# A change to a kernel

A Trainium2 kernel in Tile for eight cores. Each change is traced through the code before it is run; then its result is given, and at the end why.

## The inputs

From the reference program:

~~~python
D_MODEL = 1024
BATCH = 1
SEQ = 1024
DEPTH = 1
N_META = 16
GLA_HEADS = 4
GLA_DK = D_MODEL // 2
GLA_DV = D_MODEL
GLA_DKH = GLA_DK // GLA_HEADS
GLA_DVH = GLA_DV // GLA_HEADS
GLA_RANK = 16
GATE_TAU = 16.0
CHUNK = 64
META_PAD = CHUNK - N_META
CONF_CH = D_MODEL
CONF_K = 31
D_FF = 2816
FFN_K = 3
IN_WIDTHS = (GLA_DK, GLA_DK, GLA_DV, GLA_DV, GLA_RANK, 2 * CONF_CH, D_MODEL, D_MODEL)
N_IN = sum(IN_WIDTHS)
RMS_EPS = 1e-6
LN_EPS = 1e-5
kernel_name = "gla_conformer_gated_hybrid_block"
_drawn_inputs = setup_float32
def setup_float32(seed: int = 0) -> dict:
    key = jax.random.key(0)
    ks = jax.random.split(key, 24)
    nrm = lambda k, shape, s: jax.random.normal(k, shape, jnp.float32) * s
    return {
        "x": nrm(ks[0], (BATCH, SEQ, D_MODEL), 1.0),
        "meta_tokens": nrm(ks[1], (N_META, D_MODEL), 1.0),
        "norm_mix_g": 1.0 + nrm(ks[2], (DEPTH, D_MODEL), 0.02),
        "w_in": nrm(ks[3], (DEPTH, D_MODEL, N_IN), D_MODEL ** -0.5),
        "w_alpha_up": nrm(ks[4], (DEPTH, GLA_RANK, GLA_DK), GLA_RANK ** -0.5),
        "b_alpha": nrm(ks[5], (DEPTH, GLA_DK), 0.1),
        "gla_norm_g": 1.0 + nrm(ks[6], (DEPTH, GLA_DV), 0.02),
        "w_gla_o": nrm(ks[7], (DEPTH, GLA_DV, D_MODEL), GLA_DV ** -0.5),
        "conf_dw_w": nrm(ks[8], (DEPTH, CONF_K, CONF_CH), CONF_K ** -0.5),
        "conf_dw_b": nrm(ks[9], (DEPTH, CONF_CH), 0.02),
        "conf_ln_g": 1.0 + nrm(ks[10], (DEPTH, CONF_CH), 0.02),
        "conf_ln_b": nrm(ks[11], (DEPTH, CONF_CH), 0.02),
        "w_conf_o": nrm(ks[12], (DEPTH, CONF_CH, D_MODEL), CONF_CH ** -0.5),
        "w_out": nrm(ks[13], (DEPTH, D_MODEL, D_MODEL), D_MODEL ** -0.5),
        "norm_ffn_g": 1.0 + nrm(ks[14], (DEPTH, D_MODEL), 0.02),
        "w_up": nrm(ks[15], (DEPTH, D_MODEL, 2 * D_FF), D_MODEL ** -0.5),
        "ffn_dw_w": nrm(ks[16], (DEPTH, FFN_K, D_FF), FFN_K ** -0.5),
        "ffn_dw_b": nrm(ks[17], (DEPTH, D_FF), 0.02),
        "w_down": nrm(ks[18], (DEPTH, D_FF, D_MODEL), D_FF ** -0.5),
        "final_norm_g": 1.0 + nrm(ks[19], (D_MODEL,), 0.02),
    }
def setup_float32(seed=0):
    import zlib
    import numpy as np
    out = dict(_drawn_inputs(seed))
    spreads = {}
    factors = {'norm_mix_g': 3.497,
     'b_alpha': 3.729,
     'gla_norm_g': 8.0,
     'conf_dw_b': 19.407,
     'conf_ln_g': 59.064,
     'conf_ln_b': 64.0,
     'norm_ffn_g': 12.124,
     'ffn_dw_b': 16.78,
     'final_norm_g': 8.046}
    for name, (base, spread) in spreads.items():
        noise = np.random.default_rng([zlib.crc32(name.encode()), seed]).standard_normal(out[name].shape)
        drawn = base * np.exp(spread * noise) if base else spread * noise
        out[name] = __import__('jax').numpy.asarray(drawn.astype(out[name].dtype))
    for name, factor in factors.items():
        out[name] = (out[name] * factor).astype(out[name].dtype)
    return out
def setup_inputs():
    return {k: jnp.asarray(v).astype(jnp.bfloat16) for k, v in setup_float32(0).items()}
~~~

## The kernel

This version passes the check below. Parts that the changes do not touch are left out, as marked.

~~~python
import contextlib
import concourse.bass as bass
from concourse import mybir
BF = mybir.dt.bfloat16
F32 = mybir.dt.float32
AF = mybir.ActivationFunctionType
OP = mybir.AluOpType
PSUM = bass.MemoryType.PSUM
def input_shard_spec():
    return {
        "w_alpha_up": (None, None, ("core_a", "core_b")),
        "b_alpha": (None, ("core_a", "core_b")),
# ... lines 13 to 15 left out
def kernel(tc, ins, outs):
# ... lines 17 to 21 left out
    KT = 8
    L = 1040
    NT = 130
    HT = 65
    pid = nc.sync.partition_id()
    hd = nc.sync.snap(pid >> 1)
    def after(a, b, sync=False, why="order"):
        kind = mybir.DependencyClass.Sync if sync else mybir.DependencyClass.NoSync
        tc.add_manual_dep(a.ins, b.ins.name, mybir.DependencyInfo(kind, mybir.DependencyReason.DATA), reason=why)
    with contextlib.ExitStack() as es:
        const = es.enter_context(tc.tile_pool(name="const", bufs=1))
        work = es.enter_context(tc.tile_pool(name="work", bufs=2))
        wpool = es.enter_context(tc.tile_pool(name="wp", bufs=7))
        pmm = es.enter_context(tc.tile_pool(name="pmm", bufs=4, space=PSUM))
        ptp = es.enter_context(tc.tile_pool(name="ptp", bufs=2, space=PSUM))
        pacc = es.enter_context(tc.tile_pool(name="pacc", bufs=2, space=PSUM))
        dram = es.enter_context(tc.tile_pool(name="dram", bufs=1, space=bass.MemoryType.DRAM))
        def ps_mm(shape, name="mm"):
            return pmm.tile(shape, F32, tag="mm", name=name)
# ... lines 41 to 43 left out
        wtp = const.tile([128, 8, KT, 128], BF, name="wtp", tag="wtp")
# ... lines 45 to 51 left out
        ldx(0)
        ldx(1)
        ldx(2)
        wa = const.tile([128, KT, 32], BF, name="wa")
        nc.vector.memset(wa[:], 0.0)
        nc.sync.dma_start(out=wa[:, :, 0:16], in_=w_in[:, 3072:3088].rearrange("(k p) c -> p k c", p=128))
        wk = tp_w(0, hd * 128 + 512)
        ldx(3)
        wq = tp_w(1, hd * 128)
        ldx(4)
        ldx(5)
        wv = tp_w(2, pid * 128 + 1024)
        ldx(6)
        ldx(7)
        wc2 = tp_w(3, pid * 128 + 3088 + 1024)
        wc1 = tp_w(4, pid * 128 + 3088)
        wgc = tp_w(5, pid * 128 + 6160)
        wr = tp_w(6, pid * 128 + 2048)
        wgg = tp_w(7, pid * 128 + 5136)
        ident = const.tile([128, 128], BF, name="ident")
        nc.gpsimd.memset(ident[:], 1.0)
        nc.gpsimd.affine_select(out=ident[:], in_=ident[:], compare_op=OP.is_equal, fill=0.0, base=0,
                                pattern=[[-1, 128]], channel_multiplier=1)
        mhalf = const.tile([128, 8], F32, name="mhalf")
        nc.gpsimd.memset(mhalf[:], -0.5)
        eps6 = const.tile([128, 1], F32, name="eps6")
        nc.gpsimd.memset(eps6[:], 1e-6)
        one1 = const.tile([128, 1], F32, name="one1")
        nc.gpsimd.memset(one1[:], 1.0)
        wup = const.tile([128, 128], BF, name="wup")
        nc.vector.memset(wup[:], 0.0)
        for g in range(4):
            nc.gpsimd.dma_start(out=wup[32 * g:32 * g + 16, :], in_=ins["w_alpha_up"][0])
        vec2 = const.tile([2, 128], BF, name="vec2")
        nc.gpsimd.dma_start(out=vec2[0:1, :], in_=ins["b_alpha"][:, :])
        nc.gpsimd.dma_start(out=vec2[1:2, :], in_=ins["conf_dw_b"][:, :])
        tri = const.tile([128, 128], BF, name="tri")
        nc.gpsimd.memset(tri[:], 1.0)
        nc.gpsimd.affine_select(out=tri[:], in_=tri[:], compare_op=OP.is_ge, fill=0.0, base=0,
                                pattern=[[1, 128]], channel_multiplier=-1)
        nc.gpsimd.memset(tri[0:64, 64:128], 0.0)
        resm = const.tile([128, L], BF, name="resm")
        nc.vector.memset(resm[:], 1.0)
        nc.vector.memset(resm[:, 0:1], 0.0)
        nc.vector.memset(resm[:, 16::64], 0.0)
        ones = const.tile([128, 128], BF, name="ones")
        nc.vector.memset(ones[:], 1.0)
        cwj = const.tile([36, 4, 128], BF, name="cwj")
        nc.vector.memset(cwj[:], 0.0)
        for s in range(4):
            nc.gpsimd.dma_start(out=cwj[5 - s:36 - s, s, :], in_=ins["conf_dw_w"][0])
        vecs = const.tile([128, 128], BF, name="vecs")
        nc.vector.memset(vecs[:], 0.0)
        r0 = 0
        for nm, rows in (("gla_norm_g", 8), ("conf_ln_g", 8), ("conf_ln_b", 8),
                         ("norm_ffn_g", 8), ("ffn_dw_w", 66), ("ffn_dw_b", 22)):
            src = ins[nm]
            if nm == "ffn_dw_w":
                src = src[0].rearrange("k (m p) -> (k m) p", p=128)
            else:
                src = src[0].rearrange("(m p) -> m p", p=128)
            nc.gpsimd.dma_start(out=vecs[r0:r0 + rows, :], in_=src)
            r0 += rows
        hal = dram.tile([16, 1024], BF, name="hal")
        nc.gpsimd.dma_start(out=hal[0:2, :], in_=ins["meta_tokens"][14:16, :])
        nc.gpsimd.dma_start(out=hal[2:16, :].rearrange("(j t) d -> j t d", t=2),
                            in_=x[0:896, :].rearrange("(j q) d -> j q d", q=128)[:, 126:128, :])
        pre6 = nc.scalar.preload_act_table_set("natural_log_exp_and_others")
        wz = const.tile([128, 512], BF, name="wz", tag="aS")
        nc.vector.memset(wz[:], 0.0)
        wzp = ps_mm([128, 512], name="wzp")
        for i in range(9):
            nc.tensor.matmul(wzp[:], lhsT=wz[:, 0:128], rhs=wz[:], start=True, stop=True)
        pv0 = ptp.tile([128, 8], BF, tag="tp", name="pv0")
        nc.tensor.transpose(pv0[:], vec0[:], ident[0:8, 0:8])
        gmix = const.tile([128, 8], F32, name="gmix")
        nc.vector.tensor_copy(gmix[:], pv0[:])
        pv2 = ptp.tile([128, 2], BF, tag="tp", name="pv2")
        nc.tensor.transpose(pv2[:], vec2[:], ident[0:2, 0:2])
        v2T = const.tile([128, 2], F32, name="v2T")
# ... lines 132 to 175 stand in the diff
        qS = const.tile([128, L], BF, name="qS")
        aS = const.tile([128, L], BF, name="aS", tag="aS")
        gS = const.tile([128, L], F32, name="gS")
        bS = const.tile([128, L], F32, name="bS")
        Eq = const.tile([128, L], BF, name="Eq")
        Ek = const.tile([128, L], BF, name="Ek")
        bm = const.tile([128, 17], F32, name="bm")
        bl = const.tile([128, 17], F32, name="bl")
        T16 = 1.0 / 16.0
        def proj(w, c0, n):
            p = ps_mm([128, 512])
            for k in range(KT):
# ... lines 188 to 200 stand in the diff
            ab = work.tile([128, 400], F32, name="ab")
            nc.scalar.activation(ab[:, 0:n], pz[:, 0:n], AF.Abs, bias=balpha)
            after(nc.scalar.activation(ab[:, 0:n], ab[:, 0:n], AF.Exp, scale=-1.0), pre6)
            nc.scalar.activation(ab[:, 0:n], ab[:, 0:n], AF.Ln, bias=one1[:])
            nc.vector.tensor_sub(gS[:, c0:c0 + n], gS[:, c0:c0 + n], ab[:, 0:n])
            nc.vector.tensor_tensor_scan(out=bS[:, c0:c0 + n], data0=resm[:, c0:c0 + n], data1=gS[:, c0:c0 + n], initial=0.0,
                                         op0=OP.mult, op1=OP.add)
            ca, cb = CH[pi]
            e0 = c0
            if pi == 0:
                nc.gpsimd.tensor_copy(bm[:, 0:1], bS[:, 7:8])
                nc.gpsimd.tensor_copy(bl[:, 0:1], bS[:, 15:16])
                ca, e0 = 1, 16
            nch = cb - ca
            nc.gpsimd.tensor_copy(bm[:, ca:cb], bS[:, e0 + 31:e0 + 64 * nch:64])
# ... lines 216 to 234 stand in the diff
        exps.append(nc.scalar.activation(fs[:, 0:16], fs[:, 0:16], AF.Exp, scale=T16))
        pre18 = nc.scalar.preload_act_table_set("silu_and_others")
        for e in exps:
            after(pre18, e)
        def act18(*a, **kw):
# ... lines 240 to 260 stand in the diff
                c0, n = cols(i)
                nc.tensor.transpose(p[0:n, i - a, :], kS[:, c0:c0 + n], ident[:])
            nc.scalar.copy(kT[0:nn, a:b, :], p[0:nn, 0:b - a, :])
            p = ps_mm([128, 4, 128])
            for i in range(a, b):
                c0, n = cols(i)
# ... lines 267 to 278 stand in the diff
                for j in range(4):
                    i = 1 + 4 * grp + j
                    if 2 * i - 1 + half < 16:
                        nc.tensor.matmul(p[:, j, :], lhsT=kT[64 * half:64 * half + 64, i, :],
                                         rhs=v_sb[64 * half:64 * half + 64, i, :], start=True, stop=True)
# ... lines 284 to 311 stand in the diff
        nc.vector.tensor_copy(vT[:], pv[:])
        ggla = vT[:, 0:8]
        lng = vT[:, 8:16]
        lnb = vT[:, 16:24]
        gffn = vT[:, 24:32]
        fw = vT[:, 32:98].rearrange("p (k m) -> p k m", k=3)
        fb = vT[:, 98:120]
        snd = [const.tile([128, 8, w * NT], BF, name=f"snd{i}") for i, w in enumerate((1, 2, 2))]
        rcv = [const.tile([128, 8, w * NT], BF, name=f"rcv{i}") for i, w in enumerate((1, 2, 2))]
        def a2a(rcv, snd, name):
            with tc.collective(replica_groups=groups, shared_outs=[rcv[:]], sems=1, stream=name) as cc:
# ... lines 323 to 330 stand in the diff
                if pi == 0:
# ... lines 332 to 338 stand in the diff
            for i, rho in enumerate(rhos):
                for d in range(9):
                    for g in range(4):
                        nc.tensor.matmul(p[32 * g:32 * g + 32, 256 * i:256 * i + 260 - lo], lhsT=Wd[:, g, 4 * d + 3 - rho, :],
                                         rhs=Y[:, g, lo + d:260 + d], start=(d == 0), stop=(d == 8))
            for i, rho in enumerate(rhos):
                o = 256 * i
                if lo == 3:
                    nc.scalar.activation(snd[0][:, 0, rho - 2:rho - 1], p[:, 0:1], AF.Identity, bias=cbias)
                    o = 1
                nc.scalar.activation(snd[0][:, :, 2 + rho:NT:4], p[:, o:o + 256].rearrange("p (s t) -> p s t", t=32),
                                     AF.Identity, bias=cbias)
        nc.vector.tensor_copy(snd[0][:, 1:8, 0:2], snd[0][:, 0:7, 128:130])
        a2a(rcv[0], snd[0], "x0")
        gate_proj(wr, snd[1], NT, AF.Silu, 1.0)
        for (a, b) in ((0, 1), (1, 5), (5, 9)):
            p = ps_mm([128, 4, 128])
            for i in range(a, b):
                c0, n = cols(i)
                nc.tensor.matmul(p[:, i - a, 0:n], lhsT=v_sb[0:n, i, :], rhs=scT[0:n, i, 0:n], start=(i == a), stop=(i == 0),
                                 skip_group_check=True)
                if i > 0:
                    for half in (0, 1):
                        c = 1 + 2 * (i - 1) + half
                        nc.tensor.matmul(p[:, i - a, 64 * half:64 * half + 64], lhsT=Sp[:, c, :],
                                         rhs=qS[:, c0 + 64 * half:c0 + 64 * half + 64], start=False, stop=(i == b - 1 and half == 1),
                                         skip_group_check=True)
            if a == 0:
                nc.vector.tensor_copy(snd[1][:, 0, 0:2], p[:, 0, 14:16])
            else:
# ... lines 369 to 376 stand in the diff
                for j in range(2):
                    for n_, k in enumerate(ks):
                        nc.tensor.matmul(p[:, j, h:h + 1], lhsT=sq[:, k, HT * j:HT * j + HT], rhs=ones[:, 0:1],
                                         start=(n_ == 0), stop=(n_ == len(ks) - 1))
            st = work.tile([HT, 2, G], F32, name="st")
# ... lines 382 to 399 stand in the diff
            nc.tensor.matmul(p[:], lhsT=ones[:], rhs=crv[:, k, :], start=(k == 0), stop=(k == KT - 1))
        mu = work.tile([128, NT], F32, name="mu")
        nc.vector.tensor_scalar(out=mu[:], in0=p[:], scalar1=1.0 / 1024, scalar2=None, op0=OP.mult)
        cc_ = const.tile([128, KT, NT], BF, name="cc_", tag="Ek")
        nc.vector.tensor_tensor(out=cc_[:], in0=crv, in1=mu[:].unsqueeze(1).to_broadcast([128, KT, NT]), op=OP.subtract)
# ... lines 405 to 418 stand in the diff
            i = nc.sync.dma_start(out=dst.rearrange("p (k c) -> p k c", k=kt), in_=src.rearrange("(k p) c -> p k c", p=128))
            if len(wdma) >= 2:
                after(i, wdma[-2], sync=True, why="pace")
            wdma.append(i)
        def mat1024(src, name, tile=None):
            parts = []
            for h in range(2):
                t = tile[:, 4096 * h:4096 * h + 4096] if tile is not None else wpool.tile([128, 4096], BF, tag="w", name=f"{name}{h}")[:]
                wload(t, src[:, 512 * h:512 * h + 512], 8, 512)
                parts.append(t.rearrange("p (k c) -> p k c", k=8))
            return lambda m, k: parts[m // 4][:, k, 128 * (m % 4):128 * (m % 4) + 128]
        xo = const.tile([128, 1024], BF, name="xo")
        xh = const.tile([2, 1024], BF, name="xh", tag="mx")
        nc.sync.dma_start(out=xo[:], in_=x[bass.ds(pid * 128, 128), :])
        nc.sync.dma_start(out=xh[:], in_=hal[bass.ds(pid * 2, 2), :])
        gfin = const.tile([128, 1024], BF, name="gfin")
        nc.sync.dma_start(out=gfin[:], in_=ins["final_norm_g"].rearrange("(o d) -> o d", o=1).to_broadcast([128, 1024]))
        wco = mat1024(ins["w_conf_o"][0], "wco")
        wo_t = const.tile([128, 8192], BF, name="wo_t", tag="big")
        wo = mat1024(ins["w_gla_o"][0], "wo", wo_t)
        wout = mat1024(ins["w_out"][0], "wout")
        wu = ins["w_up"][0]
        wups = []
        pair = None
        for j in range(11):
            if 3 <= j < 7:
                if j % 2 == 1:
                    pair = const.tile([128, 8192], BF, name=f"wu{j}", tag=("uT" if j == 5 else "wtp"))
                t = pair[:, 4096 * ((j - 1) % 2):4096 * ((j - 1) % 2) + 4096]
            else:
                t = wpool.tile([128, 4096], BF, tag="w", name=f"wu{j}")[:]
            wload(t[:, 0:2048], wu[:, 256 * j:256 * j + 256], 8, 256)
            wload(t[:, 2048:4096], wu[:, 2816 + 256 * j:2816 + 256 * j + 256], 8, 256)
            wups.append(t.rearrange("p (h k c) -> p h k c", h=2, k=8))
        wd = ins["w_down"][0]
        wds = []
        for j in range(6):
            kts = 4 if j < 5 else 2
            t = wpool.tile([128, 4096], BF, tag="w", name=f"wd{j}")[:]
            wload(t[:, 0:1024 * kts], wd[512 * j:512 * j + 128 * kts, :], kts, 1024)
            wds.append(t.rearrange("p (k c) -> p k c", k=4))
        hT = const.tile([128, KT, NT], BF, name="hT")
        pt = ptp.tile([128, 8, 128], BF, tag="tp", name="pt")
        pt2 = ptp.tile([128, 8, 2], BF, tag="tp", name="pt2")
        for k in range(KT):
            nc.tensor.transpose(pt[:, k, :], xo[:, 128 * k:128 * k + 128], ident[:])
            nc.tensor.transpose(pt2[:, k, :], xh[:, 128 * k:128 * k + 128], ident[0:2, 0:2])
        nc.vector.tensor_copy(hT[:, :, 2:NT], pt[:])
        nc.vector.tensor_copy(hT[:, :, 0:2], pt2[:])
        MG = ((0, 3), (3, 6), (6, 8))
        def big(w, rhs, evac):
            for (a, b) in MG:
                p = ps_mm([128, 3, NT])
                for m in range(a, b):
# ... lines 473 to 495 stand in the diff
            nc.vector.tensor_add(mg[:, a:b, :], mg[:, a:b, :], t[:, 0:b - a, :])
        big(wo, z, ev_gla)
        h1 = const.tile([128, KT, NT], BF, name="h1", tag="qS")
        sq3 = work.tile([128, KT, NT], BF, name="sq")
        def ev_out(a, b, p):
            nc.vector.scalar_tensor_tensor(out=h1[:, a:b, :], in0=p, scalar=0.5, in1=hT[:, a:b, :], op0=OP.mult, op1=OP.add)
# ... lines 502 to 508 stand in the diff
                                           op0=OP.mult, op1=OP.mult)
        act = const.tile([128, 22, 128], BF, name="act", tag="Wd")
        for j in range(11):
            w = wups[j]
            for mm in range(2):
                m = 2 * j + mm
                p = ps_mm([128, 2, NT])
                for h in range(2):
                    for k in range(KT):
                        nc.tensor.matmul(p[:, h, :], lhsT=w[:, h, k, 128 * mm:128 * mm + 128], rhs=u2[:, k, :],
                                         start=(k == 0), stop=(k == KT - 1))
                t = work.tile([128, 128], F32, name="fft", bufs=3)
                nc.scalar.activation(t[:], p[:, 0, 2:130], AF.Identity, scale=fw[:, 2, m:m + 1], bias=fb[:, m:m + 1])
                nc.vector.scalar_tensor_tensor(out=t[:], in0=p[:, 0, 1:129], scalar=fw[:, 1, m:m + 1], in1=t[:], op0=OP.mult, op1=OP.add)
                nc.vector.scalar_tensor_tensor(out=t[:], in0=p[:, 0, 0:128], scalar=fw[:, 0, m:m + 1], in1=t[:], op0=OP.mult, op1=OP.add)
                sl = work.tile([128, 128], BF, name="ffs", bufs=3)
                act18(sl[:], t[:], AF.Silu)
                nc.vector.tensor_mul(act[:, m, :], sl[:], p[:, 1, 2:130])
        po = [pacc.tile([128, 512], F32, tag="acc", name=f"po{h}") for h in range(2)]
        for j in range(6):
            kts = 4 if j < 5 else 2
            w = wds[j]
            for kk in range(kts):
                m = 4 * j + kk
                for h in range(2):
                    nc.tensor.matmul(po[h][:], lhsT=act[:, m, :], rhs=w[:, kk, 512 * h:512 * h + 512], start=(m == 0), stop=False,
                                     skip_group_check=True)
        for k in range(KT):
            nc.tensor.matmul(po[k // 4][:, 128 * (k % 4):128 * (k % 4) + 128], lhsT=h1[:, k, 2:NT], rhs=ident[:], start=False, stop=True,
                             skip_group_check=True)
        sf = work.tile([128, 2], F32, name="sf")
        for h in range(2):
            junk = work.tile([128, 1024], BF, name="junk", bufs=1)
            nc.scalar.activation(junk[:, 0:512], po[h][:], AF.Square, accum_out=sf[:, h:h + 1])
        sf1 = work.tile([128, 1], F32, name="sf1")
        nc.vector.tensor_add(sf1[:], sf[:, 0:1], sf[:, 1:2])
        nc.vector.tensor_scalar(out=sf1[:], in0=sf1[:], scalar1=1.0 / 1024, scalar2=1e-6, op0=OP.mult, op1=OP.add)
        rf = work.tile([128, 1], F32, name="rf")
        nc.gpsimd.tensor_tensor(out=rf[:], in0=sf1[:], in1=mhalf[:, 0:1], op=OP.pow)
        fin = const.tile([128, 1024], BF, name="fin", tag="kT")
        for h in range(2):
            nc.vector.scalar_tensor_tensor(out=fin[:, 512 * h:512 * h + 512], in0=po[h][:], scalar=rf[:], in1=gfin[:, 512 * h:512 * h + 512],
                                           op0=OP.mult, op1=OP.mult)
        every = const.tile([128, 8, 1024], BF, name="every", tag="big")
        with tc.collective(replica_groups=groups, shared_outs=[every[:]], sems=1, stream="out") as cc:
            (rsem,) = cc.sems
            inc = cc.remote_dma_broadcast_einops(every[:], fin[:], remote_sem=rsem, repeat="R p f -> S p R f")
            cc.wait_inc(rsem, inc, acquire=[every[:]])
        nc.sync.dma_start(out=out[0].rearrange("(r p) d -> p r d", p=128), in_=every[:])
~~~

## The check

Each version is built for the chip and then run in the instruction-level simulator with its race detector on. The run must end, and the outputs must be finite and agree with the reference within bounds. A version can fail by a data race, a semaphore race, a deadlock, NaN or inf, wrong values, a read of memory that it has not written, or a refusal by the build. The simulator fills memory that was never written with NaN and refuses most reads of bytes that still belong to an earlier tile. Tile gives a tile its slot at its first write; tiles of one tag take their slots in the order in which the code first writes them, while other ready work may be reordered; a deadlock over slots is found when the kernel is built.

## Change 1, to the kernel above

~~~diff
--- before.py
+++ after.py
@@ -132,44 +132,28 @@
         nc.vector.tensor_copy(v2T[:], pv2[:])
         balpha = v2T[:, 0:1]
         cbias = v2T[:, 1:2]
-        m32 = const.tile([128, 32], BF, name="m32")
-        nc.vector.tensor_add(m32[:], ident[:, 0:32], ident[:, 32:64])
-        nc.vector.tensor_add(m32[:], m32[:], ident[:, 64:96])
-        nc.vector.tensor_add(m32[:], m32[:], ident[:, 96:128])
-        nc.vector.tensor_scalar(out=m32[:], in0=m32[:], scalar1=0.5, scalar2=None, op0=OP.mult)
-        cwg = const.tile([36, 4, 4, 32], BF, name="cwg")
-        nc.gpsimd.tensor_copy(cwg[:], cwj[:].rearrange("q s (g c) -> q g s c", g=4))
-        pw = ptp.tile([128, 4, 36], BF, tag="tp", name="pw")
-        for g in range(4):
-            nc.tensor.transpose(pw[:, g, :], cwg[:, g, :, :].rearrange("q s c -> q (s c)"), ident[0:36, 0:36])
-        wsc = const.tile([128, 4, 36], BF, name="wsc")
-        nc.vector.tensor_copy(wsc[:], pw[:])
-        Wd = const.tile([128, 4, 36, 32], BF, name="Wd", tag="Wd")
-        for g in range(4):
-            nc.gpsimd.tensor_tensor(out=Wd[:, g], in0=wsc[:, g, :].unsqueeze(2).to_broadcast([128, 36, 32]),
-                                    in1=m32[:].unsqueeze(1).to_broadcast([128, 36, 32]), op=OP.mult)
         uT = const.tile([128, KT, L], BF, name="uT", tag="uT")
-        sqs = []
-        for i in range(9):
+        def xtile(i):
             src = meta_sb[:] if i == 0 else x_sb[:, i - 1, :]
             n = 16 if i == 0 else 128
             c0 = 0 if i == 0 else 16 + 128 * (i - 1)
-            ss = work.tile([128, 1], F32, name="ss", bufs=3)
-            junk = work.tile([128, 1024], BF, name="junk", bufs=1)
-            a = nc.scalar.activation(junk[0:n, :], src, AF.Square, accum_out=ss[0:n, :])
-            after(a, pre6)
-            rs = work.tile([128, 1], F32, name="rs", bufs=3)
-            after(nc.scalar.activation(rs[0:n, :], ss[0:n, :], AF.Ln, scale=1.0 / 1024, bias=eps6[0:n, :]), pre6)
-            after(nc.scalar.activation(rs[0:n, :], rs[0:n, :], AF.Exp, scale=-0.5), pre6)
-            xd = work.tile([128, 128], BF, name="xd", bufs=3)
-            nc.vector.tensor_scalar(out=xd[0:n, 0:n], in0=ident[0:n, 0:n], scalar1=rs[0:n, :], scalar2=None, op0=OP.mult)
-            for h in range(2):
-                pt = (ptp, pacc)[h].tile([128, 4, 128], F32, tag=("tp", "acc")[h], name="pt")
-                for k in range(4):
-                    nc.tensor.matmul(pt[:, k, 0:n], lhsT=src[:, 512 * h + 128 * k:512 * h + 128 * k + 128], rhs=xd[0:n, 0:n],
-                                     start=True, stop=True)
-                nc.vector.tensor_tensor(out=uT[:, 4 * h:4 * h + 4, c0:c0 + n], in0=pt[:, :, 0:n],
-                                        in1=gmix[:, 4 * h:4 * h + 4].unsqueeze(2).to_broadcast([128, 4, n]), op=OP.mult)
+            with tc.high_priority():
+                ss = work.tile([128, 1], F32, name="ss", bufs=3)
+                junk = work.tile([128, 1024], BF, name="junk", bufs=1)
+                a = nc.scalar.activation(junk[0:n, :], src, AF.Square, accum_out=ss[0:n, :])
+                after(a, pre6)
+                rs = work.tile([128, 1], F32, name="rs", bufs=3)
+                after(nc.scalar.activation(rs[0:n, :], ss[0:n, :], AF.Ln, scale=1.0 / 1024, bias=eps6[0:n, :]), pre6)
+                after(nc.scalar.activation(rs[0:n, :], rs[0:n, :], AF.Exp, scale=-0.5), pre6)
+                xd = work.tile([128, 128], BF, name="xd", bufs=3)
+                nc.vector.tensor_scalar(out=xd[0:n, 0:n], in0=ident[0:n, 0:n], scalar1=rs[0:n, :], scalar2=None, op0=OP.mult)
+                for h in range(2):
+                    pt = (ptp, pacc)[h].tile([128, 4, 128], F32, tag=("tp", "acc")[h], name="pt")
+                    for k in range(4):
+                        nc.tensor.matmul(pt[:, k, 0:n], lhsT=src[:, 512 * h + 128 * k:512 * h + 128 * k + 128], rhs=xd[0:n, 0:n],
+                                         start=True, stop=True)
+                    nc.vector.tensor_tensor(out=uT[:, 4 * h:4 * h + 4, c0:c0 + n], in0=pt[:, :, 0:n],
+                                            in1=gmix[:, 4 * h:4 * h + 4].unsqueeze(2).to_broadcast([128, 4, n]), op=OP.mult)
         PIECES = [(0, 400), (400, 384), (784, 256)]
         CH = [(0, 7), (7, 13), (13, 17)]
         kS = const.tile([128, L], BF, name="kS")
@@ -188,13 +172,16 @@
                 nc.tensor.matmul(p[:, 0:n], lhsT=w[:, k, :], rhs=uT[:, k, c0:c0 + n], start=(k == 0), stop=(k == KT - 1))
             return p
         exps = []
-        for pi, (c0, n) in enumerate(PIECES):
+        def alpha(pi):
+            c0, n = PIECES[pi]
             p = ps_mm([128, 512])
             for r in range(2):
                 for g in range(4):
                     nc.tensor.matmul(p[32 * g:32 * g + 32, 0:n], lhsT=wa[:, 4 * r + g, :], rhs=uT[:, 4 * r + g, c0:c0 + n],
                                      start=(r == 0), stop=(r == 1))
-            nc.vector.tensor_copy(aS[:, c0:c0 + n], p[:, 0:n])
+            nc.scalar.copy(aS[:, c0:c0 + n], p[:, 0:n])
+        def decay(pi):
+            c0, n = PIECES[pi]
             pz = ps_mm([128, 512])
             nc.tensor.matmul(pz[:, 0:n], lhsT=wup[:], rhs=aS[:, c0:c0 + n], start=True, stop=True)
             nc.vector.tensor_scalar(out=gS[:, c0:c0 + n], in0=pz[:, 0:n], scalar1=balpha, scalar2=0.0, op0=OP.add, op1=OP.min)
@@ -216,19 +203,56 @@
             nc.gpsimd.tensor_copy(bl[:, ca:cb], bS[:, e0 + 63:e0 + 64 * nch:64])
             eS = gS
             if pi == 0:
-                nc.vector.tensor_scalar(out=eS[:, 0:16], in0=bS[:, 0:16], scalar1=bm[:, 0:1], scalar2=None, op0=OP.subtract)
+                nc.vector.tensor_scalar(out=eS[:, 0:16], in0=bS[:, 0:16], scalar1=bS[:, 7:8], scalar2=None, op0=OP.subtract)
             nc.vector.tensor_tensor(out=eS[:, e0:c0 + n].rearrange("p (c t) -> p c t", t=64),
                                     in0=bS[:, e0:c0 + n].rearrange("p (c t) -> p c t", t=64),
-                                    in1=bm[:, ca:cb].unsqueeze(2).to_broadcast([128, nch, 64]), op=OP.subtract)
+                                    in1=bS[:, e0 + 31:e0 + 64 * nch:64].unsqueeze(2).to_broadcast([128, nch, 64]), op=OP.subtract)
             nc.vector.tensor_scalar(out=eS[:, c0:c0 + n], in0=eS[:, c0:c0 + n], scalar1=640.0, scalar2=-640.0, op0=OP.min, op1=OP.max)
             exps.append(nc.scalar.activation(Eq[:, c0:c0 + n], eS[:, c0:c0 + n], AF.Exp, scale=T16))
             exps.append(nc.scalar.activation(Ek[:, c0:c0 + n], eS[:, c0:c0 + n], AF.Exp, scale=-T16))
+        def keys(pi):
+            c0, n = PIECES[pi]
             p = proj(wk, c0, n)
             nc.scalar.copy(kS[:, c0:c0 + n], p[:, 0:n])
+            nc.vector.tensor_mul(kS[:, c0:c0 + n], kS[:, c0:c0 + n], Ek[:, c0:c0 + n])
+        def queries(pi):
+            c0, n = PIECES[pi]
             p = proj(wq, c0, n)
             nc.scalar.mul(qS[:, c0:c0 + n], p[:, 0:n], 128 ** -0.5)
-            nc.vector.tensor_mul(kS[:, c0:c0 + n], kS[:, c0:c0 + n], Ek[:, c0:c0 + n])
             nc.vector.tensor_mul(qS[:, c0:c0 + n], qS[:, c0:c0 + n], Eq[:, c0:c0 + n])
+        v_sb = const.tile([128, 9, 128], BF, name="v_sb")
+        def values(a, b):
+            p = ps_mm([128, 4, 128])
+            for i in range(a, b):
+                n = 16 if i == 0 else 128
+                c0 = 0 if i == 0 else 16 + 128 * (i - 1)
+                for k in range(KT):
+                    nc.tensor.matmul(p[0:n, i - a, :], lhsT=uT[:, k, c0:c0 + n], rhs=wv[:, k, :], start=(k == 0), stop=(k == KT - 1))
+            nn = 16 if a == 0 else 128
+            nc.scalar.copy(v_sb[0:nn, a:b, :], p[0:nn, 0:b - a, :])
+        sched = es.enter_context(contextlib.ExitStack())
+        sched.enter_context(tc.manual_schedule(engines={mybir.EngineType.PE}))
+        for i in range(5):
+            xtile(i)
+        alpha(0)
+        xtile(5)
+        decay(0)
+        keys(0)
+        xtile(6)
+        queries(0)
+        alpha(1)
+        xtile(7)
+        decay(1)
+        keys(1)
+        xtile(8)
+        queries(1)
+        alpha(2)
+        values(0, 1)
+        values(1, 5)
+        decay(2)
+        keys(2)
+        queries(2)
+        values(5, 9)
         fs = const.tile([128, 17], F32, name="fs")
         nc.gpsimd.tensor_sub(fs[:], bl[:], bm[:])
         nc.gpsimd.tensor_add(fs[:, 0:16], fs[:, 0:16], bm[:, 1:17])
@@ -240,21 +264,27 @@
             i = nc.scalar.activation(*a, **kw)
             after(i, pre18)
             return i
-        v_sb = const.tile([128, 9, 128], BF, name="v_sb")
-        for (a, b) in ((0, 1), (1, 5), (5, 9)):
-            p = ps_mm([128, 4, 128])
-            for i in range(a, b):
-                n = 16 if i == 0 else 128
-                c0 = 0 if i == 0 else 16 + 128 * (i - 1)
-                for k in range(KT):
-                    nc.tensor.matmul(p[0:n, i - a, :], lhsT=uT[:, k, c0:c0 + n], rhs=wv[:, k, :], start=(k == 0), stop=(k == KT - 1))
-            nn = 16 if a == 0 else 128
-            nc.vector.tensor_copy(v_sb[0:nn, a:b, :], p[0:nn, 0:b - a, :])
+        m32 = const.tile([128, 32], BF, name="m32")
+        nc.vector.tensor_add(m32[:], ident[:, 0:32], ident[:, 32:64])
+        nc.vector.tensor_add(m32[:], m32[:], ident[:, 64:96])
+        nc.vector.tensor_add(m32[:], m32[:], ident[:, 96:128])
+        nc.vector.tensor_scalar(out=m32[:], in0=m32[:], scalar1=0.5, scalar2=None, op0=OP.mult)
+        cwg = const.tile([36, 4, 4, 32], BF, name="cwg")
+        nc.gpsimd.tensor_copy(cwg[:], cwj[:].rearrange("q s (g c) -> q g s c", g=4))
+        pw = ptp.tile([128, 4, 36], BF, tag="tp", name="pw")
+        for g in range(4):
+            nc.tensor.transpose(pw[:, g, :], cwg[:, g, :, :].rearrange("q s c -> q (s c)"), ident[0:36, 0:36])
+        wsc = const.tile([128, 4, 36], BF, name="wsc")
+        nc.vector.tensor_copy(wsc[:], pw[:])
+        Wd = const.tile([128, 4, 36, 32], BF, name="Wd", tag="Wd")
+        for g in range(4):
+            nc.gpsimd.tensor_tensor(out=Wd[:, g], in0=wsc[:, g, :].unsqueeze(2).to_broadcast([128, 36, 32]),
+                                    in1=m32[:].unsqueeze(1).to_broadcast([128, 36, 32]), op=OP.mult)
         def cols(i):
             return (0, 16) if i == 0 else (16 + 128 * (i - 1), 128)
         kT = const.tile([128, 9, 128], BF, name="kT")
         scT = const.tile([128, 9, 128], BF, name="scT")
-        for (a, b) in ((0, 1), (1, 4), (4, 7), (7, 9)):
+        def scores(a, b):
             nn = 16 if a == 0 else 128
             p = ptp.tile([128, 4, 128], BF, tag="tp", name="kTp")
             for i in range(a, b):
@@ -267,12 +297,29 @@
                 nc.tensor.matmul(p[0:n, i - a, 0:n], lhsT=kS[:, c0:c0 + n], rhs=qS[:, c0:c0 + n], start=True, stop=True)
             nc.vector.tensor_tensor(out=scT[0:nn, a:b, 0:nn], in0=p[0:nn, 0:b - a, 0:nn],
                                     in1=tri[0:nn, 0:nn].unsqueeze(1).to_broadcast([nn, b - a, nn]), op=OP.mult)
-        p0 = ps_mm([128, 128], name="kv0")
-        nc.tensor.matmul(p0[:], lhsT=kT[0:16, 0, :], rhs=v_sb[0:16, 0, :], start=True, stop=True)
-        W = work.tile([128, 128], F32, name="W", bufs=3)
-        nc.vector.tensor_copy(W[:], p0[:])
+        th = const.tile([128, 4, 260], BF, name="th", tag="th")
+        Y = const.tile([128, 4, 268], BF, name="Y")
+        nc.vector.memset(Y[:, :, 0:8], 0.0)
+        def proj4(w, g):
+            p = ps_mm([128, 512])
+            for k in range(KT):
+                for s in range(4):
+                    nc.tensor.matmul(p[32 * s:32 * s + 32, 0:260], lhsT=w[:, k, 32 * g:32 * g + 32], rhs=uT[:, k, s:L:4],
+                                     start=(k == 0), stop=(k == KT - 1))
+            return p
+        def gated(g):
+            p2 = proj4(wc2, g)
+            act18(th[:, g, :], p2[:, 0:260], AF.Tanh, scale=0.5)
+            p1 = proj4(wc1, g)
+            nc.vector.scalar_tensor_tensor(out=Y[:, g, 8:268], in0=th[:, g, :], scalar=1.0, in1=p1[:, 0:260], op0=OP.add, op1=OP.mult)
         Sp = const.tile([128, 17, 128], BF, name="Sp")
-        for grp in (0, 1):
+        Wst = [None]
+        def state0():
+            p0 = ps_mm([128, 128], name="kv0")
+            nc.tensor.matmul(p0[:], lhsT=kT[0:16, 0, :], rhs=v_sb[0:16, 0, :], start=True, stop=True)
+            Wst[0] = work.tile([128, 128], F32, name="W", bufs=3)
+            nc.vector.tensor_copy(Wst[0][:], p0[:])
+        def states(grp):
             kv = []
             for half in (0, 1):
                 p = pacc.tile([128, 4, 128], F32, tag="acc", name="kv")
@@ -284,28 +331,25 @@
                 kv.append(p)
             for j in range(4):
                 for half in (0, 1):
+                    W = Wst[0]
                     c = 2 * (1 + 4 * grp + j) - 1 + half
                     nc.scalar.activation(Sp[:, c, :], W[:], AF.Copy, scale=fs[:, c - 1:c])
                     if c < 16:
                         W2 = work.tile([128, 128], F32, name="W", bufs=3)
                         nc.vector.scalar_tensor_tensor(out=W2[:], in0=W[:], scalar=fs[:, c - 1:c], in1=kv[half][:, j, :],
                                                        op0=OP.mult, op1=OP.add)
-                        W = W2
-        th = const.tile([128, 4, 260], BF, name="th", tag="th")
-        Y = const.tile([128, 4, 268], BF, name="Y")
-        nc.vector.memset(Y[:, :, 0:8], 0.0)
-        def proj4(w, g):
-            p = ps_mm([128, 512])
-            for k in range(KT):
-                for s in range(4):
-                    nc.tensor.matmul(p[32 * s:32 * s + 32, 0:260], lhsT=w[:, k, 32 * g:32 * g + 32], rhs=uT[:, k, s:L:4],
-                                     start=(k == 0), stop=(k == KT - 1))
-            return p
-        for g in range(4):
-            p2 = proj4(wc2, g)
-            act18(th[:, g, :], p2[:, 0:260], AF.Tanh, scale=0.5)
-            p1 = proj4(wc1, g)
-            nc.vector.scalar_tensor_tensor(out=Y[:, g, 8:268], in0=th[:, g, :], scalar=1.0, in1=p1[:, 0:260], op0=OP.add, op1=OP.mult)
+                        Wst[0] = W2
+        gated(0)
+        gated(1)
+        scores(0, 1)
+        scores(1, 4)
+        scores(4, 7)
+        gated(2)
+        scores(7, 9)
+        state0()
+        states(0)
+        gated(3)
+        states(1)
         pv = ptp.tile([128, 128], BF, tag="tp", name="pv")
         nc.tensor.transpose(pv[:], vecs[:], ident[:])
         vT = const.tile([128, 128], F32, name="vT")
@@ -323,8 +367,9 @@
                 (rsem,) = cc.sems
                 inc = cc.remote_dma_broadcast_einops(rcv[:], snd[:], remote_sem=rsem, rearrange="R p S f -> S p R f")
                 cc.wait_inc(rsem, inc, acquire=[rcv[:]])
-        def gate_proj(w, dst, o, func, scale):
-            for pi, (c0, n) in enumerate(((14, 386), (400, 384), (784, 256))):
+        def gate_proj(w, dst, o, func, scale, pieces=(0, 1, 2)):
+            for pi in pieces:
+                c0, n = ((14, 386), (400, 384), (784, 256))[pi]
                 p = proj(w, c0, n)
                 a, b = ((0, 3), (3, 6), (6, 8))[pi]
                 lo = 0
@@ -332,7 +377,8 @@
                     act18(dst[:, 0, o:o + 2], p[:, 0:2], func, scale=scale)
                     lo = 2
                 act18(dst[:, a:b, o + 2:o + NT], p[:, lo:n].rearrange("p (s t) -> p s t", t=128), func, scale=scale)
-            nc.vector.tensor_copy(dst[:, 1:8, o:o + 2], dst[:, 0:7, o + 128:o + 130])
+            if 2 in pieces:
+                nc.vector.tensor_copy(dst[:, 1:8, o:o + 2], dst[:, 0:7, o + 128:o + 130])
         for rhos in ((0, 1), (2,), (3,)):
             p = ps_mm([128, 512])
             lo = 4 if rhos[0] < 2 else 3
@@ -369,8 +415,7 @@
                 nc.vector.tensor_copy(snd[1][:, a - 1:b - 1, 2:NT], p[:])
         nc.vector.tensor_copy(snd[1][:, 1:8, 0:2], snd[1][:, 0:7, 128:130])
         a2a(rcv[1], snd[1], "x1")
-        gate_proj(wgc, snd[2], 0, AF.Tanh, 0.5)
-        def rstd(sq, groups_of_k, dim, eps, dst):
+        def rstd_sum(sq, groups_of_k, dim, eps):
             G = len(groups_of_k)
             p = ps_mm([HT, 2, G])
             for h, ks in enumerate(groups_of_k):
@@ -382,18 +427,19 @@
             nc.vector.tensor_scalar(out=st[:], in0=p[:], scalar1=1.0 / dim, scalar2=eps, op0=OP.mult, op1=OP.add)
             nc.gpsimd.tensor_tensor(out=st[:], in0=st[:], in1=mhalf[0:HT, 0:2 * G].rearrange("p (j h) -> p j h", j=2), op=OP.pow)
             dg = work.tile([HT, G, 2, HT], BF, name="dg")
-            pb = ps_mm([128, G * 2 * HT] if G == 1 else [128, 512])
             for h in range(G):
                 nc.vector.tensor_tensor(out=dg[:, h], in0=ident[0:HT, 0:HT].unsqueeze(1).to_broadcast([HT, 2, HT]),
                                         in1=st[:, :, h:h + 1].to_broadcast([HT, 2, HT]), op=OP.mult)
-            for h in range(G):
-                if h % 2 == 0 and h > 0:
-                    pb = ps_mm([128, 512])
-                nc.tensor.matmul(pb[:, NT * (h % 2):NT * (h % 2) + NT], lhsT=ones[0:HT, :], rhs=dg[:, h].rearrange("p j t -> p (j t)"),
-                                 start=True, stop=True)
-                if h % 2 == 1 or G == 1:
-                    w_ = min(G, 2)
-                    nc.vector.tensor_copy(dst[:, h + 1 - w_:h + 1, :], pb[:, 0:w_ * NT].rearrange("p (h t) -> p h t", h=w_))
+            return dg
+        def rstd_bcast(dg, G, dst):
+            for h0 in range(0, G, 2):
+                w_ = min(2, G - h0)
+                pb = ps_mm([128, 512])
+                for i in range(w_):
+                    nc.tensor.matmul(pb[:, NT * i:NT * i + NT], lhsT=ones[0:HT, :], rhs=dg[:, h0 + i].rearrange("p j t -> p (j t)"),
+                                     start=True, stop=True)
+                nc.vector.tensor_copy(dst[:, h0:h0 + w_, :], pb[:, 0:w_ * NT].rearrange("p (h t) -> p h t", h=w_))
+        gate_proj(wgc, snd[2], 0, AF.Tanh, 0.5, (0,))
         crv = rcv[0][:]
         p = ps_mm([128, NT])
         for k in range(KT):
@@ -405,14 +451,27 @@
         sq2 = work.tile([128, KT, NT], BF, name="sq")
         nc.vector.tensor_mul(sq2[:], cc_[:], cc_[:])
         rln = work.tile([128, 1, NT], BF, name="rln")
-        rstd(sq2, [range(8)], 1024.0, 1e-5, rln)
+        gate_proj(wgc, snd[2], 0, AF.Tanh, 0.5, (1, 2))
+        dln = rstd_sum(sq2, [range(8)], 1024.0, 1e-5)
+        gate_proj(wgg, snd[2], NT, AF.Tanh, 0.5, (0,))
+        rstd_bcast(dln, 1, rln)
         sc_ = const.tile([128, KT, NT], BF, name="sc_", tag="th")
         for q4 in range(2):
             s4 = slice(4 * q4, 4 * q4 + 4)
             nc.vector.tensor_tensor(out=cc_[:, s4, :], in0=cc_[:, s4, :], in1=rln[:].to_broadcast([128, 4, NT]), op=OP.mult)
             for k in range(4 * q4, 4 * q4 + 4):
                 act18(sc_[:, k, :], cc_[:, k, :], AF.Silu, scale=lng[:, k:k + 1], bias=lnb[:, k:k + 1])
-        gate_proj(wgg, snd[2], NT, AF.Tanh, 0.5)
+        gate_proj(wgg, snd[2], NT, AF.Tanh, 0.5, (1,))
+        rrv = rcv[1][:, :, NT:2 * NT]
+        rg = const.tile([128, KT, NT], BF, name="rg", tag="Eq")
+        nc.vector.tensor_tensor(out=rg[:], in0=rrv, in1=ggla.unsqueeze(2).to_broadcast([128, KT, NT]), op=OP.mult)
+        orv = rcv[1][:, :, 0:NT]
+        sq = work.tile([128, KT, NT], BF, name="sq")
+        nc.vector.tensor_mul(sq[:], orv, orv)
+        z = const.tile([128, KT, NT], BF, name="z", tag="kS")
+        nc.vector.tensor_mul(z[:], orv, rg[:])
+        dgl = rstd_sum(sq, [(2 * h, 2 * h + 1) for h in range(4)], 256.0, 1e-6)
+        gate_proj(wgg, snd[2], NT, AF.Tanh, 0.5, (2,))
         a2a(rcv[2], snd[2], "x2")
         wdma = []
         def wload(dst, src, kt, n):
@@ -473,23 +532,16 @@
                     for k in range(KT):
                         nc.tensor.matmul(p[:, m - a, :], lhsT=w(m, k), rhs=rhs[:, k, :], start=(k == 0), stop=(k == KT - 1))
                 evac(a, b, p[:, 0:b - a, :])
-        rrv = rcv[1][:, :, NT:2 * NT]
-        tcf = rcv[2][:, :, 0:NT]
-        rg = const.tile([128, KT, NT], BF, name="rg", tag="Eq")
-        nc.vector.tensor_tensor(out=rg[:], in0=rrv, in1=ggla.unsqueeze(2).to_broadcast([128, KT, NT]), op=OP.mult)
-        orv = rcv[1][:, :, 0:NT]
-        sq = work.tile([128, KT, NT], BF, name="sq")
-        nc.vector.tensor_mul(sq[:], orv, orv)
-        z = const.tile([128, KT, NT], BF, name="z", tag="kS")
-        nc.vector.tensor_mul(z[:], orv, rg[:])
         rog = const.tile([128, 4, NT], BF, name="rog")
-        rstd(sq, [(2 * h, 2 * h + 1) for h in range(4)], 256.0, 1e-6, rog)
+        rstd_bcast(dgl, 4, rog)
         nc.vector.tensor_tensor(out=z[:].rearrange("p (h s) t -> p h s t", s=2), in0=z[:].rearrange("p (h s) t -> p h s t", s=2),
                                 in1=rog[:].unsqueeze(2).to_broadcast([128, 4, 2, NT]), op=OP.mult)
+        tcf = rcv[2][:, :, 0:NT]
         tg = rcv[2][:, :, NT:2 * NT]
         mg = const.tile([128, KT, NT], BF, name="mg", tag="aS")
         big(wco, sc_, lambda a, b, p: nc.vector.scalar_tensor_tensor(out=mg[:, a:b, :], in0=tcf[:, a:b, :], scalar=1.0, in1=p,
                                                                      op0=OP.add, op1=OP.mult))
+        sched.close()
         def ev_gla(a, b, p):
             t = work.tile([128, 3, NT], BF, name="cft")
             nc.vector.scalar_tensor_tensor(out=t[:, 0:b - a, :], in0=tg[:, a:b, :], scalar=1.0, in1=p, op0=OP.add, op1=OP.mult)
@@ -502,7 +554,7 @@
             nc.vector.tensor_mul(sq3[:, a:b, :], h1[:, a:b, :], h1[:, a:b, :])
         big(wout, mg, ev_out)
         rff = work.tile([128, 1, NT], BF, name="rln")
-        rstd(sq3, [range(8)], 1024.0, 1e-6, rff)
+        rstd_bcast(rstd_sum(sq3, [range(8)], 1024.0, 1e-6), 1, rff)
         u2 = const.tile([128, KT, NT], BF, name="u2", tag="resm")
         for k in range(KT):
             nc.vector.scalar_tensor_tensor(out=u2[:, k, :], in0=h1[:, k, :], scalar=gffn[:, k:k + 1], in1=rff[:, 0, :],
~~~

### Trace

1. The diff in order.
- The `m32`/`cwg`/`pw`/`wsc`/`Wd` block moves from before the x tiles to after `act18`. The x loop becomes `xtile(i)` under `tc.high_priority()` (tags ss, junk, rs, xd, tp, acc; writes `uT`).
- The PIECES loop splits into `alpha`, `decay`, `keys` and `queries`. The `aS` copy moves to ScalarE.
- The `eS` subtraction reads `bS` columns instead of `bm`. `values` moves up, evacuated by ScalarE. A `manual_schedule` on PE opens and the calls are interleaved.
- The score loop becomes `scores`, the kv code becomes `state0`/`states` with `Wst`, and the conv projection becomes `gated`, interleaved.
- `gate_proj` gains `pieces`. `rstd` splits into `rstd_sum` and `rstd_bcast`.
- `rg`, `sq`, `z` and the gla sum move before `a2a(rcv[2], ...)`. `sched.close()` follows `big(wco, ...)`.

2. Does every piece read only written `uT` columns? `xtile(0)` writes 0:16 and `xtile(i)` writes 16+128(i-1) onward, 128 wide. Five tiles reach column 528, so `alpha(0)`, `keys(0)` and `queries(0)` on 0:400 are covered. `alpha(1)` reads 400:784 after `xtile(6)`, which ends at 16+768=784. `alpha(2)` reads 784:1040 after `xtile(8)`, which ends at 1040. `values(1,5)` reads up to 528, and `values(5,9)` comes last. All reads follow their writes in code, so Tile tracks each as a real dependency.

3. Can the fixed PE order wait on itself through PSUM slots?
- "tp" has 2 slots: pv0, pv2, nine `pt` tiles, `pw`, the four kTp, `pv`, then `pt` and `pt2`. PE writes them in that same order, and each is freed by a DVE or ACT reader that needs no later PE work.
- `pw` was moved after the x tiles both in code and in PE order, so the tag order and the PE order agree.
- "acc" has 2 slots: nine x halves, then kv for `states(0)` (two tiles), then kv for `states(1)`, then `po`. The second kv pair waits for the W chain of `states(0)`. That chain needs `fs`, `W` from `state0` and the kv data, all earlier on PE.
- "mm" has 4 slots. In `decay(0)`, `pz` needs `aS`, which ScalarE copies from the `alpha(0)` tile; the readers of `pz` are DVE and ACT. `keys(0)` is evacuated by `nc.scalar.copy`, with no PE input.

No cycle is found here.

4. Could ACT ordering close a loop through `pre18`? `pre18` follows every entry of `exps`: six Eq/Ek exponentials and the `fs` one. The xtile Ln/Exp calls feed `uT`, then `alpha`, `decay` and `exps`, so they precede it by data; the Exp/Ln on `ab` likewise. `gated(0)` is the first `act18` user on PE's path, and it stands after `queries(2)` and `values(5,9)`. Every exponential's PE input is before it. `exps` is filled by calls made before the `for e in exps` loop. The Copy calls added on ScalarE need no particular set: the Trainium skill's ScalarE page lists copy among the cheap functions in every set. The table choice is safe.

5. Are the new `eS` operands right? Piece 0: `e0`=16, `nch`=6, slice 47:400:64 gives 47, 111, ..., 367, six columns, matching `bm[:, 1:7]`. Piece 1: 431:784:64 gives six columns. Piece 2: 784+31=815, stop 1040, four columns, 815 to 1007. `scalar1=bS[:, 7:8]` is the column formerly copied into `bm[:, 0:1]`. `eS = gS` is a different buffer from `bS`, so no input is overwritten. Operands are SBUF F32 from partition 0, legal on VectorE. The GpSimd copies of `bm`/`bl` still feed `fs`. Values are the same.

6. `aS` shares its tag with `wz` and later `mg`. `aS` is first written by `alpha(0)`, after the nine warmup matmuls that read `wz` on the same PE queue and before `mg`. A ScalarE PSUM read into a BF16 SBUF tile is legal. The reader is `wup`'s matmul in `decay`, which stands after `alpha` for each piece.

7. Who writes what the kv code reads? `state0` needs `kT[0:16, 0]` from `scores(0,1)` and `v_sb[0:16, 0]` from `values(0,1)`. `states(0)` reads i=1..4, given by `scores(1,4)` and `scores(4,7)`. `states(1)` reads i=5..8, given by `scores(4,7)` and `scores(7,9)`. For grp 0, c runs 1 to 8; for grp 1, 9 to 16. At c=16, `if c < 16` skips the unwritten kv part. `Wst[0]` carries W from c=8 into grp 1; only one W plus its successor is live, against `bufs=3`. `Sp` columns 1..16 are what the output matmuls use (1+2·7+1=16).

8. `Wd` is now built after `fs`. Its reader is the conv loop, later in the code. `cwj` and `ident` are written long before. `Y[:, g, 8:268]` is filled for g=0..3, and 0:8 by the memset before `gated(0)`. Closed.

9. Does splitting `gate_proj` leave gaps in `snd[2]`? For offset 0: pieces (0,), then (1, 2). For NT: (0,), (1,), (2,). Piece 0 writes slabs 0:3 and the two head columns; 1 writes 3:6; 2 writes 6:8. The halo copy to 1:8 reads 0:7 and runs only with piece 2 present, the last each time. Both halves are full before `a2a(rcv[2], ...)`.

10. Could the earlier read of `rcv[1]` stall PE in a cycle across cores? `dgl = rstd_sum(...)` on PE waits for x1. x1 sends `snd[1]`, made by `gate_proj(wr, ...)` and the gla matmuls earlier on PE in every core. The sum over `crv` likewise needs x0, sent earlier. x2 needs the last `wgg` piece after that sum, but nothing before it needs x2. `rcv[1]` reads follow `acquire=[rcv[1]]`.

11. `rstd_bcast` for G=1: `w_`=1, bank columns 0:130 written and read. For G=4: h0=0 and 2, columns 0:260 of 512, two tiles. Each matmul is a complete `start`/`stop` write, and `start` of the second clears bits, not data, as the Trainium skill's PSUM page states. "dg" has 2 slots: `dln` and `dgl`, the third later; "sq" follows sq2, sq, sq3. `dgl` is freed by `rstd_bcast(dgl, ...)`, before sq3's.

12. Reused const tags: `rg` on Eq, `z` on kS, `cc_` on Ek, `sc_` on th. The last old readers are the `queries` multiply, the score matmuls, the `keys` multiply and the `gated` STT, all earlier in code. `wu3` on wtp and `wu5` on uT wait for the final `wgg` projection, which precedes `pt` on PE. Within the manual region `big(wco)` needs only the first `wload`s on the seven-slot pool, which need no later matmul. No new SBUF tile is introduced.

13. The riskiest access is the PE-ordered wait for `rcv[1]` in `dgl`. It closes because `a2a(rcv[1], snd[1], "x1")` has all its PE inputs earlier. Remaining doubt is the builder's manual scheduling, combined with high priority. The forecast is a pass.

Verdict before the run: it passes the check (chance of passing: 86 in 100).

### Result

The version passed the check.

## Why change 1 passed

A near version read memory that it had not written, or went out of bounds:

~~~text
concourse.bass_interp.WorkerFailure: Worker process crashed during simulation: 1 (exit code 1), 2 (exit code 1), 3 (exit code 1), 4 (exit code 1), 5 (exit code 1), 6 (exit code 1), 7 (exit code 1), 8 (exit code 1)
Worker 1 raised RuntimeError: Attempt to read data for sbuf tensor Ek_214 (id: 32) accessed memory that's uninitialized
(The other workers' errors are in this exception's `raised`, and on stderr.)
~~~

From that version to this one:

~~~diff
--- before.py
+++ after.py
@@ -247,9 +247,9 @@
         xtile(8)
         queries(1)
+        alpha(2)
         values(0, 1)
         values(1, 5)
-        alpha(2)
+        decay(2)
         keys(2)
-        decay(2)
         queries(2)
         values(5, 9)
~~~

`decay(pi)` and `keys(pi)` are now separate functions, so the call order decides which of them touches `Ek` first. `decay` writes it with `nc.scalar.activation(Ek[:, c0:c0 + n], eS[:, c0:c0 + n], AF.Exp, scale=-T16)`. `keys` reads it in `nc.vector.tensor_mul(kS[:, c0:c0 + n], kS[:, c0:c0 + n], Ek[:, c0:c0 + n])`. In this version the calls run `alpha`, `decay`, `keys`, `queries` for each of the three pieces, so columns 784:1040 of `Ek` are written by `decay(2)` before `keys(2)` multiplies by them. `queries(2)` likewise finds `Eq` written.

The near version called `keys(2)` before `decay(2)`. A dependency tracker that follows the traced accesses can only order the later write after the read; it cannot supply a value. The message says a read of `Ek_214` met uninitialized memory. It does not name the instruction, but the multiply in `keys` is the only printed reader of `Ek` under that name, and every line after the tile's definition is printed, so the pair is that multiply with its missing exponential. The near version also had `alpha(2)` after the first two values calls; `alpha(2)` still preceded `decay(2)`, so that move explains nothing.

The rule, write before first read in traced order, comes from the stated check and the message. What a chip would compute from the unwritten bytes is not run.

The trace in hindsight. The forecast was right. The decisive order was not tested, though: step 2 checks only `uT`, step 4 checks the exponentials against `pre18`, and step 12 names the `keys` and `queries` multiplies only as last readers before tag reuse. No step shows that `decay` writes `Ek` and `Eq` before those multiplies, and step 13 calls the wait for `rcv[1]` the riskiest access. The recounts hold: 528, 784 and 1040 for `uT`; six, six and four `bS` columns; c from 1 to 16. The pass settles the doubt of step 13 about manual scheduling with high priority, for the build and the simulator only. Step 12 takes `wgg` to be a part of `wtp`; that rests on `tp_w`, whose lines are left out.

To carry over. When a loop body is split into functions and their calls are interleaved, check for every piece, the last included, that the call writing each shared buffer precedes the call reading it.
